# A change to a kernel

A Trainium2 kernel in Tile. Each change is traced through the code before it is run; then its result is given, and at the end why.

## The inputs

From the reference program:

~~~python
D_MODEL = 1024
BATCH = 1
SEQ = 256
DEPTH = 1
CHUNK = 64
MIX_WIDTH = D_MODEL
CONV_WIDTH = MIX_WIDTH // 2
CONV_KSIZE = 31
RW_WIDTH = MIX_WIDTH - CONV_WIDTH
RW_HEAD_DIM = 64
RW_HEADS = RW_WIDTH // RW_HEAD_DIM
LORA_W = 64
LORA_A = 64
LORA_G = 128
RW_PROJ = 3 * RW_WIDTH + LORA_W + LORA_A + LORA_G
IN_PROJ = 2 * CONV_WIDTH + RW_PROJ
PEER_HEADS = 8
PEER_NKEYS = 128
PEER_TOPK = 16
PEER_QDIM = 256
PEER_N_EXPERTS = PEER_NKEYS * PEER_NKEYS
PEER_TOKEN_BLOCK = 128
ALPHA = (2.0 * DEPTH) ** 0.25
BETA = (8.0 * DEPTH) ** -0.25
LN_EPS = 1e-5
GN_EPS = 64e-5
MEM_LEN = 256
HEAD_DIM = 64
EPS = 1e-6
CONV_CH = D_MODEL // 4
MOBA_WIDTH = D_MODEL // 2
N_MOBA_HEADS = MOBA_WIDTH // HEAD_DIM
GLA_WIDTH = D_MODEL // 4
N_GLA_HEADS = 4
GLA_DV = GLA_WIDTH // N_GLA_HEADS
GLA_DK = GLA_DV // 2
GLA_KEY_WIDTH = N_GLA_HEADS * GLA_DK
GLA_GATE_RANK = 16
GLA_GATE_NORMALIZER = 16.0
GLA_CHUNK = 64
MOBA_BLOCK = 256
MOBA_TOPK = 3
MOBA_QCHUNK = 32
CONV_K = 3
N_XATTN_HEADS = 4
def setup_inputs(seed=0):
    out = dict(first_inputs(seed))
    for name, value in second_inputs(seed + 1).items():
        if name != "x":
            out[name + "_2"] = value
    return out
def setup_inputs(seed=0):
    import zlib
    import numpy as np
    out = dict(_drawn_inputs(seed))
    spreads = {}
    factors = {'cond_b': 3.762,
     'conv_b': 6.8,
     'conv_ln_g': 8.0,
     'conv_ln_b': 8.0,
     'rw_w2': 8.0,
     'rw_a0': 8.0,
     'rw_kk': 8.0,
     'rw_ka': 7.241,
     'rw_rk': 3.635,
     'rw_lnx_g': 8.0,
     'rw_lnx_b': 8.0,
     'sc_conv_b_2': 6.086,
     'gla_b_gate_2': 8.0,
     'gla_norm_g_2': 3.992,
     'norm_xattn_g_2': 8.0,
     'norm_mem_g_2': 7.272,
     'ffn_conv_b_2': 23.459,
     'norm_ffn_g_2': 8.0}
    for name, (base, spread) in spreads.items():
        noise = np.random.default_rng([zlib.crc32(name.encode()), seed]).standard_normal(out[name].shape)
        drawn = base * np.exp(spread * noise) if base else spread * noise
        out[name] = __import__('jax').numpy.asarray(drawn.astype(out[name].dtype))
    for name, factor in factors.items():
        out[name] = (out[name] * factor).astype(out[name].dtype)
    return out
~~~

## The kernel

This version passes the check below. Parts that the changes do not touch are left out, as marked.

~~~python
import math
from contextlib import ExitStack
import numpy as np
import concourse.bass as bass
import concourse.tile as tile
from concourse import mybir
from concourse._compat import with_exitstack
F32 = mybir.dt.float32
F32R = mybir.dt.float32r
BF16 = mybir.dt.bfloat16
F16 = mybir.dt.float16
U32 = mybir.dt.uint32
AF = mybir.ActivationFunctionType
OP = mybir.AluOpType
AX = mybir.AxisListType
P = 128
T = 256
D = 1024
KC = 8
ALPHA = 2.0 ** 0.25
LN_EPS = 1e-5
GN_EPS = 64e-5
EPS = 1e-6
RES_EPS = LN_EPS / ALPHA**2
NEXP = 128
NFF = 2752
NZA = 74
NTK = 20
NCAND = 88
UW = 30 + 256 + 1
# ... lines 31 to 37 stand in the diff
    ("final_norm_g_2", 8), ("sc_conv_w_2", 6), ("sc_conv_b_2", 2),
    ("gla_norm_g_2", 1), ("ffn_conv_w_2", 129), ("ffn_conv_b_2", 43),
]
COL0 = {}
_o = 0
for _n, _w in COLS:
    COL0[_n] = _o
    _o += _w
NCOL = _o
C64 = -math.exp(-0.5)
def _consts():
# ... lines 49 to 55 stand in the diff
    tri = np.concatenate([-mid, inc - mid, mid], 1)
    parts["tri_w"] = tri * np.float32(C64)
    parts["tri_g"] = tri / 16.0
    parts["msk"] = np.concatenate([i[:, None] < i[None, :], i[:, None] <= i[None, :]], 1) * 1.0
    parts["hblk"] = (i[:, None] // 32 == np.arange(T)[None, :] // 64) * 1.0
    lv = []
    for n in (1, 2, 4, 8, 16, 32, 64):
        a, b = i[:, None], i[None, :]
        lv.append((a // (2 * n) == b // (2 * n)) & (b % (2 * n) >= n) & (a % (2 * n) < n))
    parts["lvl"] = np.concatenate(lv, 1) * 1.0
    parts["m32"] = (i[:, None] % 32 == np.arange(32)[None, :]) * 1.0
    parts["eps"] = np.broadcast_to(np.array([LN_EPS, GN_EPS, EPS, RES_EPS])[None, :], (P, 4))
    parts["nhalf"] = np.full((P, 1), -0.5)
    parts["iota"] = np.broadcast_to(i[None, :], (P, P)) * 1.0
    parts["iota16"] = np.broadcast_to(np.arange(16)[None, :], (P, 16)) * 1.0
    r16 = np.arange(16)
    parts["start16"] = np.broadcast_to(np.where(r16 < 4, 8 + 8 * r16 - 8 * (r16 == 0), 24 + 4 * r16)[None, :], (P, 16)) * 1.0
    tt = np.concatenate([i, i + P])
# ... lines 74 to 80 stand in the diff
        off[k] = (w, sum(a.shape[1] for a in arrs[w]), v.shape[1])
        arrs[w].append(v.astype(np.float32))
    return off, [np.ascontiguousarray(np.concatenate(a, 1)) for a in arrs]
CONST_OFF, CONST = _consts()
def _col(v):
    v = np.asarray(v).reshape(-1)
    return v.reshape(-1, P).T
def _blocks(w):
    k, n = w.shape
    return np.ascontiguousarray(w.reshape(k // P, P, n // P, P).transpose(2, 1, 0, 3).reshape(n // P, P, k))
# ... lines 91 to 97 stand in the diff
    a["c_row"] = np.ascontiguousarray(np.broadcast_to(i["c"], (P, D)))
    fcw, fcb = i["ffn_conv_w_2"][0], i["ffn_conv_b_2"][0]
    order = np.concatenate([np.arange(0, 21 * P), np.arange(NFF, NFF + 21 * P), np.arange(21 * P, NFF), np.arange(NFF + 21 * P, 2 * NFF)])
    src = {
        "conv_w": np.concatenate([i["conv_w"], np.zeros((1, 512), np.float32)], 0).reshape(8, 4, 4, 4, 32).transpose(2, 3, 0, 1, 4).reshape(-1),
        "sc_conv_w_2": i["sc_conv_w_2"][0].reshape(3, 2, P).transpose(1, 0, 2).reshape(-1),
        "gla_norm_g_2": np.concatenate([i["gla_norm_g_2"][0], i["gla_norm_g_2"][0]]),
        "ffn_conv_w_2": fcw[:, order].reshape(3, 43, P).transpose(1, 0, 2).reshape(-1),
        "ffn_conv_b_2": fcb[order],
    }
    a["cols"] = np.ascontiguousarray(np.concatenate([_col(src.get(n, i[n])) for n, _ in COLS], 1))
    a["consts0"], a["consts1"], a["consts2"], a["consts3"] = CONST
    pairs = [j for b in range(8) for j in (b, 8 + b)] + list(range(16, 48))
    a["cond"] = i["cond_w"].T.reshape(48, P, D)[pairs].transpose(1, 0, 2)
# ... lines 112 to 115 left out
    a["w_in"] = np.concatenate([head.reshape(KC, P, D), _blocks(wr[:, :512]), _blocks(wr[:, 1024:1536])] + cv, 0)
    a["w2"] = np.concatenate([i["rw_w2"], i["rw_w0"][None, :]], 0)
    a["a2"] = np.ascontiguousarray(i["rw_a2"])
    a["g2"] = np.ascontiguousarray(i["rw_g2"])
    a["w_out"] = i["w_out"].reshape(KC, P, D)
    a["wq"] = _blocks(i["peer_wq"])
    a["keys"] = np.ascontiguousarray(np.stack([i["peer_k1"], i["peer_k2"]], 1).transpose(3, 0, 1, 2).reshape(P, 8 * 2 * P))
    u = i["peer_u"].reshape(P, P, KC, P)
    a["u"] = np.ascontiguousarray(u.transpose(1, 3, 2, 0).reshape(NEXP, P, D))
    a["v"] = np.ascontiguousarray(i["peer_v"].reshape(P, P, D).transpose(1, 0, 2))
# ... lines 126 to 129 left out
    a["w_out_2"] = i["w_out_2"][0].reshape(KC, P, D)
    a["xwq"] = _blocks(i["xattn_wq_2"][0])
    a["xwkv"] = _blocks(i["xattn_wkv_2"][0])
    a["xwo"] = np.ascontiguousarray(i["xattn_wo_2"][0].reshape(2, P, D))
    a["w_up"] = _blocks(i["ffn_w_up_2"][0][:, order])
    wd = i["ffn_w_down_2"][0]
    a["w_down"] = np.concatenate([wd, wd[21 * P:]], 0).reshape(22, P, D)
    return {k: np.ascontiguousarray(v) for k, v in a.items()}
# ... lines 138 to 140 left out
def body(ctx: ExitStack, tc: tile.TileContext, A: dict, out: bass.AP):
    nc = tc.nc
    pe, act, dve, pool, sp = nc.tensor, nc.scalar, nc.vector, nc.gpsimd, nc.sync
    cp = ctx.enter_context(tc.tile_pool(name="cp", bufs=1))
    wp = ctx.enter_context(tc.tile_pool(name="wp", bufs=1))
    pp = ctx.enter_context(tc.tile_pool(name="pp", bufs=8, space=bass.MemoryType.PSUM))
    def bank(name="bk"):
        return pp.tile([P, 512], F32, tag="bk", name=name)
    cols = cp.tile([P, NCOL], F32, name="cols")
    cst = [cp.tile(CONST[0].shape, F32, name="cst0"), None, cp.tile(CONST[2].shape, F32, name="cst2"), None]
    def col(name, j=0, n=1):
        o = COL0[name] + j
        return cols[:, o : o + n]
# ... lines 154 to 165 stand in the diff
        t = wp.tile([P, D], F32, tag="wraw", name="wraw", bufs=3)
        sp.dma_start(t, src)
        return t
    def wsplit(raw, sub=None):
        hi = wp.tile([P, D], F32R, tag="whi", name="whi", bufs=3)
        lo = wp.tile([P, D], F32R, tag="wlo", name="wlo", bufs=3)
        act.activation(hi, raw, AF.Copy)
        (sub or dve).tensor_tensor(lo, raw, hi, op=OP.subtract)
        return hi, lo
    def wload(src, sub=None):
        return wsplit(wraw(src), sub)
    def mm3(wh, wl, job):
# ... lines 178 to 193 left out
    def ahead():
        key = next(seq)
        if key:
            n, j = key
            cur.append((key, wload(A[n][j], pool if j % 2 and (n == "wq" and j > 2 or n == "u" and j < 8) else dve)))
# ... lines 199 to 205 left out
    def kjob(acc, ahi, alo, first, last):
        return [(accv(acc, b), ahi, alo, first and b % 2 == 0, last and b % 2 == 1) for b in range(KC)]
# ... lines 208 to 210 left out
    def project_t(n, j, acc, ahi, alo, first, last):
        wh, wl = take((n, j))
        prods = [(k, tb) for tb in range(2) for k in range(3)] if last else [(k, tb) for k in range(3) for tb in range(2)]
        for k, tb in prods:
            z, w = ((ahi, wh), (alo, wh), (ahi, wl))[k]
            for half in range(2):
                pe.matmul(acc[tb][half], z[:, tb * P : (tb + 1) * P], w[:, half * 512 : half * 512 + 512], start=first and k == 0, stop=last and k == 2)
        ahead()
    def mod_row(row, b0, dgs):
        for i in range(2):
            dg = dgs()
            dve.tensor_tensor(dg, ident[:, None, :].to_broadcast([P, 4, P]), mod[:, b0 + 4 * i : b0 + 4 * i + 4, None].to_broadcast([P, 4, P]), op=OP.mult)
            ps = bank()
            pe.matmul(ps, ones, dg.rearrange("p a n -> p (a n)"), start=True, stop=True)
            act.activation(row[:, 512 * i : 512 * i + 512], ps, AF.Copy)
    def tok_add(z, acc, row, x, nm):
        for half in range(2):
            dve.tensor_tensor(z[:, 512 * half : 512 * half + 512], acc[half], row[:, 512 * half : 512 * half + 512], op=OP.mult)
        dve.scalar_tensor_tensor(z, z, 1.0, x, op0=OP.mult, op1=OP.add, accum_out=nm)
        dve.tensor_scalar(nm, nm, -1.0 / D, None, op0=OP.mult)
    def tok_rstd(r, z, nm, eps, junk):
        act.activation(junk, z, AF.Square, bias=nm, accum_out=r)
        dve.tensor_scalar(r, r, 1.0 / D, eps, op0=OP.mult, op1=OP.add)
        pool.tensor_tensor(r, r, con("nhalf"), op=OP.pow)
    def to_feat(h, tb, pst):
        for b in range(KC):
            o = (b % 2) * T + tb * P
            pe.transpose(pst[b // 2][:, o : o + P], h[:, b * P : (b + 1) * P], ident)
    def accv(acc, b):
        return acc[b // 2][:, (b % 2) * T : (b % 2) * T + T]
    def rms_split(x3, gname, hi, lo, sq, b):
        g = col(gname, b)
        act.activation(hi[:, b], x3[:, b], AF.Copy, scale=g)
        dve.scalar_tensor_tensor(lo[:, b], x3[:, b], g, hi[:, b], op0=OP.mult, op1=OP.subtract)
        act.activation(sq[:, b], x3[:, b], AF.Square)
    def rms_scale(sq, rs):
        ps = bank()
        colsum(ps[:, :T], ones, sq, KC)
        rsqrt_(rs, ps[:, :T], 1.0 / D, EPS)
    def evac(dst, ps, rs):
        dve.tensor_tensor(dst, ps, rs, op=OP.mult)
    def hs(h):
        return slice((h % 2) * 64, (h % 2) * 64 + 64)
    def asplit(hi, lo, x):
        act.activation(hi, x, AF.Copy)
        dve.tensor_tensor(lo, x, hi, op=OP.subtract)
    def bc(ap, n):
        return ap[:, None, :].to_broadcast([P, n, ap.shape[-1]])
    EPSC = {LN_EPS: 0, GN_EPS: 1, EPS: 2, RES_EPS: 3}
    def rsqrt_(o, src, scale, eps):
        e = con("eps")[:, EPSC[eps] : EPSC[eps] + 1] if eps else 0.0
        act.activation(o, src, AF.Ln, scale=scale, bias=e)
        act.activation(o, o, AF.Exp, scale=-0.5)
# ... lines 264 to 266 left out
    def layer_norm(pl, x3, xc, sq, n, nm, eps=LN_EPS):
        ps = bank()
        colsum(ps[:, :T], ones, x3, n)
        mean = pl.tile([P, T], F32, tag="ln_mean", name=f"mean_{nm}")
        act.activation(mean, ps[:, :T], AF.Copy, scale=1.0 / (n * P))
        ps2 = bank()
        for b in range(n):
            dve.tensor_tensor(xc[:, b], x3[:, b], mean, op=OP.subtract)
            act.activation(sq[:, b], xc[:, b], AF.Square)
            pe.matmul(ps2[:, :T], ones, sq[:, b], start=b == 0, stop=b == n - 1)
        rstd = pl.tile([P, T], F32, tag="ln_rstd", name=f"rstd_{nm}")
        rsqrt_(rstd, ps2[:, :T], 1.0 / (n * P), eps)
        return rstd
    def modmul(w, b, c_row, junk):
        dve.scalar_tensor_tensor(junk, w, 1.0, c_row, op0=OP.mult, op1=OP.mult, accum_out=mod[:, b : b + 1])
    def modblk(b, c_row, junk):
        modmul(wraw(A["cond"][:, b]), b, c_row, junk)
    def modfin(b0, n, one):
        m = mod[:, b0 : b0 + n]
        if one:
            dve.scalar_tensor_tensor(m, m, 1.0, col("cond_b", b0, n), op0=OP.add, op1=OP.add)
        else:
            dve.tensor_tensor(m, m, col("cond_b", b0, n), op=OP.add)
    dr = ctx.enter_context(tc.tile_pool(name="dr", bufs=1, space=bass.MemoryType.DRAM))
    ug_d = [dr.tile([P, UW], F32, name=f"ug_d{b}") for b in range(4)]
    xk_d = dr.tile([P, 2, T], F32, name="xk_d")
    xv_d = dr.tile([P, 2, T], F32, name="xv_d")
    c0 = ExitStack()
    ph0 = c0.enter_context(tc.tile_pool(name="ph0", bufs=1))
    with ExitStack() as c1:
        pa = c1.enter_context(tc.tile_pool(name="pa", bufs=1))
# ... lines 298 to 305 stand in the diff
        def pair_load():
            k = len(pair)
            src = A["cond"][:, 2 * k : 2 * k + 2]
            if k < 4:
                t = tl([P, 2, D], "cw", ("X1", "X2", "X3", "X4")[k])
                sp.dma_start(t, src)
                pair.append((t[:, 0], t[:, 1]))
            elif k < 6:
                t = cw4[:, 2 * k - 8 : 2 * k - 6]
                sp.dma_start(t, src)
                pair.append((t[:, 0], t[:, 1]))
            else:
                pair.append([tl([P, D], "cw", n) for n in (("rT", "vT"), ("gT", "t1"))[k - 6]])
                for i in range(2):
                    sp.dma_start(pair[k][i], src[:, i])
            if k < 3:
                raws.append(wraw(A["w_in"][k]))
            else:
                raws.append(tl([P, D], "raw", ("ug", "yc", "bon", "vN", "Pf")[k - 3]))
                sp.dma_start(raws[k], A["w_in"][k])
# ... lines 326 to 331 stand in the diff
        g2 = tl([P, 512], "g2")
        zw = tl([P, 512], "zw", "sgt", BF16)
        pool.memset(zw, 0.0)
        def keep_warm(n):
            ps = bank("warm")
# ... lines 337 to 362 stand in the diff
        def mods(b):
            modmul(pair[b][0], b, c_row, junk)
            modmul(pair[b][1], 8 + b, c_row, junk)
            modfin(b, 1, False)
# ... lines 367 to 374 stand in the diff
                mods(b + 1)
            asplit(ahi[:, b], alo[:, b], xc[:, b])
        pool.tensor_scalar(omu, col("mu_shift", 0, 14), -1.0, 1.0, op0=OP.mult, op1=OP.add)
        sp.dma_start(w2, A["w2"])
# ... lines 379 to 384 stand in the diff
        ug = tl([P, 4, UW], "ug")
        yc = tl([P, 4, T], "yc")
        pool.memset(ug[:, :, 0:30], 0.0)
        pool.memset(ug[:, :, UW - 1 :], 0.0)
        def proj(blk):
            ps = bank()
            project("w_in", blk, ps[:, :T], ahi, alo)
            return ps[:, :T]
        def conv_in(b, gate, val):
            sgt = tl([P, T], "sgt")
            act.activation(sgt, gate(), AF.Sigmoid)
            dve.tensor_tensor(ug[:, b, 30 : 30 + T], val(), sgt, op=OP.mult)
            sp.dma_start(ug_d[b], ug[:, b])
            i = len(stack)
            us = cv[:, (i % 2) * UC : (i % 2 + 1) * UC].rearrange("p (q t) -> p q t", q=4)
            for k in range(4):
                sp.dma_start(us[32 * k : 32 * k + 32], ug_d[b].rearrange("(q c) x -> c q x", q=4)[:, :, k : k + 28 + T])
# ... lines 402 to 405 left out
        def conv(b):
            us, wd = stack[b]
            wc = col("conv_w", b * 32, 32)
            pool.tensor_tensor(wd, con("m32")[:, None, :].to_broadcast([P, 32, 32]), wc[:, :, None].to_broadcast([P, 32, 32]), op=OP.mult)
# ... lines 410 to 413 left out
            act.activation(yc[:, b], ps[:, 0:T], AF.Identity, bias=col("conv_b", b))
        def shifted(ps, mu_j, dst):
            act.activation(dst, ps, AF.Copy, scale=omu[:, mu_j : mu_j + 1])
            dve.scalar_tensor_tensor(dst[:, 1:], ps[:, : T - 1], col("mu_shift", mu_j), dst[:, 1:], op0=OP.mult, op1=OP.add)
# ... lines 418 to 426 left out
        wdad = tl([P, T], "wdad")
# ... lines 428 to 440 left out
        def bsum(x3):
            o = [bank(), bank()]
            for j in range(2):
                pe.matmul(o[j], bones, x3[:, 2 * j : 2 * j + 2], start=True, stop=True)
            return o
        R0, V0 = 8, 12
        shifted(accv(acc, 0), 12, wdad)
        for b in range(4):
            shifted(accv(acc, 2 + b), 4 + b, kT[:, b])
        th = tl([65, T], "th")
        dve.memset(th[64:65, :], 1.0)
        act.activation(th[0:64, :], wdad[0:64, :], AF.Tanh)
        conv_in(1, lambda: accv(acc, 6), lambda: accv(acc, 7))
        shifted(accv(acc, 1), 13, gd)
        act.activation(gd, gd, AF.Sigmoid)
        shifted(proj(R0), 0, rT[:, 0])
        for tb in range(2):
# ... lines 458 to 461 left out
        for hp in range(4):
            ps = bank()
            pe.matmul(ps[:, :T], a2[:, hp * P : (hp + 1) * P], wdad, start=True, stop=True)
            act.activation(aT[:, hp], ps[:, :T], AF.Sigmoid, bias=col("rw_a0", hp))
        shifted(proj(R0 + 2), 2, rT[:, 2])
        for hp in range(4):
            act.activation(t1[:, hp], kT[:, hp], AF.Square, scale=col("rw_kk", hp))
# ... lines 469 to 472 left out
        act.activation(t1, t1, AF.Exp, scale=-0.5)
        shifted(proj(R0 + 3), 3, rT[:, 3])
        def decays(hp):
            ps = bank()
            for tb in range(2):
                pe.matmul(ps[:, tb * 130 : tb * 130 + 130], sg[:, tb, hp * P : (hp + 1) * P], con("tri_w"), start=True, stop=True)
            pv = ps[:, 0:260].rearrange("p (t n) -> p t n", t=2)
            act.activation(Pf[:, hp], pv, AF.Exp)
            act.activation(iP[:, hp].rearrange("p (t n) -> p t n", t=2), pv[:, :, 1:129], AF.Exp, scale=-1.0)
# ... lines 482 to 500 left out
        pool.tensor_scalar(oka, col("rw_ka", 0, 4), -1.0, 1.0, op0=OP.mult, op1=OP.add)
        for hp in range(4):
            dve.tensor_scalar(t2[:, hp], aT[:, hp], col("rw_ka", hp), oka[:, hp : hp + 1], op0=OP.mult, op1=OP.add)
# ... lines 504 to 510 left out
        for hp in range(4):
            ps = bank()
            pe.matmul(ps[:, :T], g2[:, hp * P : (hp + 1) * P], gd, start=True, stop=True)
            act.activation(gT[:, hp], ps[:, :T], AF.Copy)
# ... lines 515 to 518 left out
        AB = tl([P, 16, 2, P], "ABt", "AB")
        mskb = con("msk")[:, None, :].to_broadcast([P, 2, 256])
# ... lines 521 to 532 left out
        W = tl([P, 16, P], "W", "X3")
        idb = ident[:, None, :].to_broadcast([P, 4, P])
        offs = {}
        def gsl(g):
            return slice(g * 4, g * 4 + 4)
        def lv_off(li, g):
            off = tl([P, 4, P], "off", bufs=4)
            lv = con("lvl")[:, li * P : li * P + P]
            pool.tensor_tensor(off, AB[:, gsl(g), 0, :], lv[:, None, :].to_broadcast([P, 4, P]), op=OP.mult)
            offs[li, g] = off
        def lv0(g):
            off = offs[0, g]
            dve.tensor_tensor(TT[:, gsl(g)], off, idb, op=OP.add)
            ps = bank()
            for uu in range(4):
                pe.transpose(ps[:, uu * P : (uu + 1) * P], off[:, uu], ident)
            dve.tensor_tensor(TN[:, gsl(g)], r3(ps, 4), idb, op=OP.add)
        def lvW(li, g):
# ... lines 551 to 554 left out
            act.activation(W[:, gsl(g)], r3(ps, 4), AF.Copy)
            if li < 6:
                lv_off(li + 1, g)
        def lvD(li, g):
            if li < 6:
                ps2 = bank()
                for uu in range(4):
                    pe.matmul(ps2[:, uu * P : (uu + 1) * P], TT[:, g * 4 + uu], W[:, g * 4 + uu], start=True, stop=True)
                dve.tensor_tensor(TN[:, gsl(g)], TN[:, gsl(g)], r3(ps2, 4), op=OP.add)
                return
            ps1 = bank()
            for uu in range(4):
                pe.matmul(ps1[:, uu * P : (uu + 1) * P], W[:, g * 4 + uu], TT[:, g * 4 + uu], start=True, stop=True)
            dve.tensor_tensor(TT[:, gsl(g)], TT[:, gsl(g)], r3(ps1, 4), op=OP.add)
        def lvT(li, g):
            ps1 = bank()
            for uu in range(4):
                pe.transpose(ps1[:, uu * P : (uu + 1) * P], TN[:, g * 4 + uu], ident)
            act.activation(TT[:, gsl(g)], r3(ps1, 4), AF.Copy)
# ... lines 574 to 577 left out
        def to_tok(srcs, dst):
            ps = bank()
            for hp in range(4):
                pe.transpose(ps[:, hp * P : (hp + 1) * P], srcs(hp), ident)
            act.activation(dst, ps, AF.Copy)
        def akv(g):
# ... lines 584 to 591 left out
            act.activation(dst, r3(ps[:, 0:256], 4), AF.Copy)
        def side():
# ... lines 594 to 603 left out
            for pr in range(2):
                ps = bank()
                for hp in range(4):
                    pe.transpose(ps[:, hp * P : (hp + 1) * P], AR[:, pr, hp, 1, 0], ident)
                act.activation(RH1.rearrange("p (h r) x n -> p r h x n", r=2)[:, pr, :, 0], ps.rearrange("p (h r n) -> p r h n", h=4, r=2)[:, pr], AF.Copy)
                yield
            for g in range(4):
                akv(g)
                yield
        for u0 in range(0, 16, 4):
            amat(bT, AB, u0)
            lv_off(0, u0 // 4)
        sd = side()
        for g in range(4):
            lv0(g)
            lv_off(1, g)
            if g % 2 == 0:
                conv(3 - g * 3 // 2)
# ... lines 622 to 628 stand in the diff
            if k + 1 < len(todo):
                lvW(*todo[k + 1])
            lvD(li, g)
# ... lines 632 to 640 stand in the diff
                xcc, sqc = tl([P, 4, T], "xcc", "vT"), tl([P, 4, T], "sqc", "ug")
                rstdc = layer_norm(pa, yc, xcc, sqc, 4, "conv")
                ychi, yclo = tl([P, 4, T], "ychi", "yc", F32R), tl([P, 4, T], "yclo", "ug", F32R)
                for b in range(4):
                    dve.tensor_tensor(xcc[:, b], xcc[:, b], rstdc, op=OP.mult)
                    act.activation(xcc[:, b], xcc[:, b], AF.Silu, scale=col("conv_ln_g", b), bias=col("conv_ln_b", b))
                    asplit(ychi[:, b], yclo[:, b], xcc[:, b])
        for b in mrest:
            modblk(b, c_row, junk)
        modfin(16, 8, False)
        dve.tensor_scalar(mod[:, 16:24], mod[:, 16:24], 1.0 / ALPHA, None, op0=OP.mult)
        modfin(24, 8, False)
        modfin(32, 8, True)
        HG = tl([P, 16, 2, 64], "HG", "X4")
        for g in range(4):
# ... lines 656 to 663 left out
            act.activation(dst, r3(ps[:, 0 : 4 * n], 4), AF.Copy)
# ... lines 665 to 667 left out
        ps = bank()
        for hp in range(4):
            o = ps[:, hp * P : (hp + 1) * P]
            s = slice(hp * P, (hp + 1) * P)
            pe.matmul(o, bN[:, s], HG[:, 2 * hp : 2 * hp + 2, 1], start=True, stop=False)
            pe.matmul(o, kN[:, s], vN[:, 0, s], start=False, stop=True)
        for hp in range(4):
            dve.scalar_tensor_tensor(Sb[:, hp], ps[:, hp * P : (hp + 1) * P], psc[:, hp : hp + 1], bones, op0=OP.mult, op1=OP.mult)
        QT = tl([P, 4, P], "QT", "RH1")
        ps = bank()
        for h in range(8):
            pe.matmul(ps[hs(h), (h // 2) * P : (h // 2 + 1) * P], HG[:, 8 + h, 0], AB[:, 8 + h, 1], start=True, stop=True)
        for pr in range(2):
            dve.tensor_tensor(QT[hs(pr)], r3(ps, 4)[hs(pr)], AR[hs(pr), pr, :, 1, 1], op=OP.add)
        yT = tl([P, 4, T], "yT", "rT")
        yT2 = c2(yT)
        for tb in range(2):
            ps = bank()
            for h in range(8):
                u = tb * 8 + h
                o = ps[hs(h), (h // 2) * P : (h // 2 + 1) * P]
                pe.matmul(o, HG[:, u, 1], AB[:, u, 1], start=True, stop=False)
                pe.matmul(o, vN[:, tb, h * 64 : h * 64 + 64], AK[:, u, 1], start=False, stop=True)
            act.activation(yT2[:, :, tb], r3(ps, 4), AF.Copy)
        ps = bank()
        for hp in range(4):
            pe.matmul(ps[:, hp * P : (hp + 1) * P], Sb[:, hp], QT[:, hp], start=True, stop=True)
        dve.tensor_tensor(yT2[:, :, 1], yT2[:, :, 1], r3(ps, 4), op=OP.add)
        acc = [[bank() for _ in range(2)] for _ in range(2)]
        for k in range(2):
            project_t("w_out", k, acc, ychi[:, k], yclo[:, k], k == 0, False)
        rows = [tl([P, D], f"row{i}", t) for i, t in enumerate(("vN", "Pf", "vT"))]
        mod_row(rows[0], 16, lambda: tl([P, 4, P], "dg", "off", bufs=4))
        for i in range(2):
            act.dma_start(rows[1 + i], A["rows"][:, i])
        mn = bsum(yT)
        for j in range(2):
            dve.scalar_tensor_tensor(yT[:, 2 * j : 2 * j + 2], r3(mn[j], 2), -1.0 / 64, yT[:, 2 * j : 2 * j + 2], op0=OP.mult, op1=OP.add)
            act.activation(t1[:, 2 * j : 2 * j + 2], yT[:, 2 * j : 2 * j + 2], AF.Square)
# ... lines 707 to 710 left out
        for j in range(2):
            rsqrt_(t1[:, 2 * j : 2 * j + 2], r3(vr[j], 2), 1.0 / 64, GN_EPS)
        project_t("w_out", 3, acc, ychi[:, 3], yclo[:, 3], False, False)
        for hp in range(4):
            dve.scalar_tensor_tensor(yT[:, hp], yT[:, hp], col("rw_lnx_g", hp), t1[:, hp], op0=OP.mult, op1=OP.mult)
            dve.scalar_tensor_tensor(yT[:, hp], yT[:, hp], col("rw_lnx_b", hp), bon[:, hp], op0=OP.add, op1=OP.add)
# ... lines 717 to 721 left out
        act.dma_start(memT, A["memT"])
        m_s = tl([P, 2, KC, T], "m_s", "AB", F32R)
        msq = tl([P, KC, T], "msq", "X1")
        mrs = tl([P, T], "mrs", "wdad")
# ... lines 726 to 735 left out
        lnb = tl([P, 2, 2, D], "lnb1", "AK")
        z, zu = lnb[:, 0], lnb[:, 1]
        h2 = tl([P, 2, D], "h2", "X2")
        st = tl([P, 4, 2], "st", "oka2")
        for tb in range(2):
            tok_add(z[:, tb], acc[tb], rows[0], xt[:, tb], st[:, 0, tb : tb + 1])
            tok_rstd(st[:, 1, tb : tb + 1], z[:, tb], st[:, 0, tb : tb + 1], RES_EPS, junk)
            dve.scalar_tensor_tensor(zu[:, tb], z[:, tb], st[:, 0, tb : tb + 1], rows[1], op0=OP.add, op1=OP.mult)
        for tb in range(2):
            n2, r2 = st[:, 2, tb : tb + 1], st[:, 3, tb : tb + 1]
            dve.scalar_tensor_tensor(xt[:, tb], zu[:, tb], st[:, 1, tb : tb + 1], rows[2], op0=OP.mult, op1=OP.add, accum_out=n2)
            dve.tensor_scalar(n2, n2, -1.0 / D, None, op0=OP.mult)
            tok_rstd(r2, xt[:, tb], n2, LN_EPS, junk)
            for half in range(2):
                sl = slice(512 * half, 512 * half + 512)
                dve.tensor_scalar(h2[:, tb, sl], xt[:, tb, sl], n2, r2, op0=OP.add, op1=OP.mult)
# ... lines 752 to 756 left out
        for tb in range(2):
            ps = bank()
            for b in range(2):
                pe.transpose(ps[:, b * P : (b + 1) * P], xv[:, b, tb * P : (tb + 1) * P], ident)
            act.activation(xvN[:, tb], ps[:, :T], AF.Copy)
# ... lines 762 to 765 left out
        pst = [bank() for _ in range(4)]
        for tb in range(2):
            to_feat(h2[:, tb], tb, pst)
        for b in range(KC):
            m1, m0 = mod[:, 32 + b : 33 + b], mod[:, 24 + b : 25 + b]
            act.activation(hhi[:, b], accv(pst, b), AF.Identity, scale=m1, bias=m0)
            if b % 3 == 2:
                act.activation(hf[:, b], accv(pst, b), AF.Identity, scale=m1, bias=m0)
            else:
                dve.tensor_scalar(hf[:, b], accv(pst, b), m1, m0, op0=OP.mult, op1=OP.add)
            dve.tensor_tensor(hlo[:, b], hf[:, b], hhi[:, b], op=OP.subtract)
    with ExitStack() as c2:
# ... lines 778 to 782 left out
        pk = ck.enter_context(tc.tile_pool(name="pk", bufs=1))
# ... lines 784 to 786 left out
        for k, n in enumerate(("start16", "iota16")):
            act.activation(tab[:, k], con(n)[:, :, None].to_broadcast([P, 16, 16]), AF.Copy)
# ... lines 789 to 797 left out
        def query(h):
            q = pk.tile([P, 2, T], F32, tag="q", name="q", bufs=2)
            for half in range(2):
                ps = bank()
                project("wq", 2 * h + half, ps[:, :T], hhi, hlo)
                act.activation(q[:, half], ps[:, :T], AF.Copy)
            ky = pk.tile([P, 2, P], F32, tag="ky", name="ky", bufs=2)
            act.dma_start(ky, A["keys"][:, h * 256 : h * 256 + 256])
            ps = bank()
            for tb in range(2):
                for half in range(2):
                    pe.matmul(ps[:, (tb * 2 + half) * P : (tb * 2 + half + 1) * P], q[:, half, tb * P : (tb + 1) * P], ky[:, half], start=True, stop=True)
            s_ = pk.tile([P, 2, 2, P], F32, tag="s_", name="s_", bufs=3)
            act.activation(s_.rearrange("p a b n -> p (a b n)"), ps, AF.Copy)
            stage[h] = s_
        def topk_steps():
            for h in range(8):
                for tb in range(2):
                    for half in range(2):
                        scr = pk.tile([P, P], F32, tag="scr", name="scr", bufs=2)
                        top16(stage[h][:, tb, half], scr, vals[:, tb, half, h], idxs[:, tb, half, h])
                        yield
            for tb in range(2):
# ... lines 821 to 824 left out
                for p0, i0, n, m in ((0, 0, 1, 16), (16, 1, 3, 8), (40, 4, 12, 4)):
                    sh = [P, 8, n, m]
                    o = cand[:, :, p0 : p0 + n * m].rearrange("p h (i j) -> p h i j", j=m)
                    pool.tensor_tensor(o, v1[:, :, i0 : i0 + n, None].to_broadcast(sh), v2[:, :, None, 0:m].to_broadcast(sh), op=OP.add)
# ... lines 829 to 835 left out
                dve.tensor_tensor(ex, sc, sc[:, :, 0:1].to_broadcast([P, 8, 16]), op=OP.subtract)
                act.activation(ex, ex, AF.Exp)
                dve.tensor_reduce(sm, ex, axis=AX.X, op=OP.add)
# ... lines 839 to 843 left out
                msk = pk.tile([P, 8, 16], U32, tag="mskj", name="mskj")
                dve.tensor_scalar(t, pf, 16.0, 2.0, op0=OP.is_ge, op1=OP.mult)
                dve.scalar_tensor_tensor(t, pf, 40.0, t, op0=OP.is_ge, op1=OP.add)
                dve.tensor_scalar(msk, t, -4.0, 15.0, op0=OP.mult, op1=OP.add)
                dve.tensor_tensor(msk, msk, ci, op=OP.bitwise_and)
                jf = pk.tile([P, 8, 16], F16, tag="jf", name="jf")
                dve.tensor_copy(jf, msk)
                yield
                srcs = [ex]
                for half, pos, op in ((0, pf, OP.is_ge), (1, jf, OP.is_equal)):
                    sh = [P, 8, 16, 16]
                    w2 = pk.tile([P, 8, 16, 2], F16, tag="w2", name="w2", bufs=2)
                    if half == 0:
                        dve.tensor_copy(ip[:, :, 1:17], idxs[:, tb, 0])
                        dve.tensor_tensor(w2, ip[:, :, 1:17, None].to_broadcast([P, 8, 16, 2]), ip[:, :, 0:16, None].to_broadcast([P, 8, 16, 2]), op=OP.subtract)
# ... lines 859 to 861 left out
                    dve.tensor_tensor(eq, pos[:, :, None, :].to_broadcast(sh), tab[:, half][:, None].to_broadcast(sh), op=op)
# ... lines 863 to 866 left out
                    for n in (8, 4, 2):
                        dve.tensor_tensor(eq[:, :, 0:n], eq[:, :, 0:n], eq[:, :, n : 2 * n], op=OP.add)
                    dve.tensor_tensor(sel, eq[:, :, 0], eq[:, :, 1], op=OP.add)
                    srcs.append(sel)
                    yield
                for j, sr in enumerate(srcs):
                    ps = bank()
                    pe.transpose(ps[:, :P], sr.rearrange("p h k -> p (h k)"), ident)
                    act.activation(hkT[:, j, tb * P : (tb + 1) * P], ps[:, :P], AF.Copy)
                yield
        steps = topk_steps()
        for h in range(8):
            query(h)
            if h:
                for _ in range(4):
                    next(steps)
        def gate_octet(to, nj):
            sh = [P, 4, P, 2]
            tsl = slice(to * 8, to * 8 + 8)
# ... lines 886 to 893 left out
            for half in range(2):
                ps = bank()
                for tt in range(4):
                    o = ps[:, tt * P : (tt + 1) * P]
                    q, r = 2 * half + tt // 2, tt % 2
# ... lines 899 to 901 left out
                t0 = to * 8 + half * 4
                for zt, b0, b1 in ((ZGa, 0, NZA), (zgb[0], NZA, NEXP)):
# ... lines 904 to 907 left out
                    if m < b1:
                        act.activation(zt[:, m - b0 : b1 - b0, t0 : t0 + 4], gv[:, m:b1], AF.Copy, scale=2.0**-15)
# ... lines 910 to 921 left out
        for jp in range(NTK):
            u_pair(jp, 0)
            for _ in range(2):
                next(steps, None)
        for _ in steps:
# ... lines 927 to 934 left out
        act.activation(ghl[:, 0], hkT[:, 0], AF.Copy, scale=2.0**15)
        dve.scalar_tensor_tensor(ghl[:, 1], hkT[:, 0], 2.0**15, ghl[:, 0], op0=OP.mult, op1=OP.subtract)
        i16 = pg.tile([P, 2, T], F16, name="i16")
        act.activation(i16, hkT[:, 1:3], AF.Copy)
        io2 = pg.tile([P, P, 2], F16, name="io2")
        act.activation(io2, con("iota")[:, :, None].to_broadcast([P, P, 2]), AF.Copy)
# ... lines 941 to 948 left out
        pv = c2.enter_context(tc.tile_pool(name="pv", bufs=1))
        c_row, junk = pv.tile([P, D], F32, tag="c_row2", name="c_row2"), pv.tile([P, D], BF16, tag="junk2", name="junk2")
        act.dma_start(c_row, A["c_row"])
        y2 = [[bank() for _ in range(2)] for _ in range(2)]
        for g in range(NEXP // 4):
            tg = ("X3", "X4")[g % 2]
            zs = ph0.tile([P, 2, 4, T], F32R, tag=tg, name="zs")
            for half in range(2):
                j = 4 * g + 2 * half
                src = ZGa[:, j : j + 2] if j < NZA else ZGb[:, j - NZA : j - NZA + 2]
                asplit(zs[:, 0, 2 * half : 2 * half + 2], zs[:, 1, 2 * half : 2 * half + 2], src)
            if g == 4:
                act.activation(c_row, c_row, AF.Silu)
            if 8 <= g < 16:
                modblk(32 + g, c_row, junk)
# ... lines 964 to 966 left out
            if g == 20:
                modfin(40, 8, False)
                dve.tensor_scalar(mod[:, 40:48], mod[:, 40:48], 1.0 / ALPHA, None, op0=OP.mult)
                mrow = pv.tile([P, D], F32, tag="c_row2", name="mrow")
                mod_row(mrow, 40, lambda: pv.tile([P, 4, P], F32, tag="junk2", name="dg"))
                for i, n in enumerate(("ln2_g", "ln2_b")):
                    pool.tensor_tensor(mod[:, 24 + 8 * i : 32 + 8 * i], col(n, 0, 8), col("norm_mix_g_2", 0, 8), op=OP.mult)
        z = ph0.tile([P, 2, D], F32, tag="X3", name="z2")
        zn = ph0.tile([P, 2, D], F32, tag="X4", name="zn2")
        st = pv.tile([P, 2, 2], F32, name="st2")
        junk = pv.tile([P, D], BF16, tag="junk2", name="junk2")
        pst = [bank() for _ in range(4)]
        for tb in range(2):
            nm, r = st[:, 0, tb : tb + 1], st[:, 1, tb : tb + 1]
            tok_add(z[:, tb], y2[tb], mrow, xt[:, tb], nm)
            tok_rstd(r, z[:, tb], nm, RES_EPS, junk)
            for half in range(2):
                sl = slice(512 * half, 512 * half + 512)
                dve.tensor_scalar(zn[:, tb, sl], z[:, tb, sl], nm, r, op0=OP.add, op1=OP.mult)
            to_feat(zn[:, tb], tb, pst)
        xres = cp.tile([P, KC, T], F32, tag="xt", name="xres")
    c0.close()
    with ExitStack() as c3:
        pb = c3.enter_context(tc.tile_pool(name="pb", bufs=1))
        cst[3] = pb.tile(CONST[3].shape, F32, name="cst3")
        act.dma_start(cst[3], A["consts3"])
# ... lines 993 to 995 left out
        for b in range(KC):
            ps = accv(pst, b)
            act.activation(hi[:, b], ps, AF.Identity, scale=mod[:, 24 + b : 25 + b], bias=mod[:, 32 + b : 33 + b])
            if b % 3 == 2:
                act.activation(xres[:, b], ps, AF.Identity, scale=col("ln2_g", b), bias=col("ln2_b", b))
            else:
                dve.tensor_scalar(xres[:, b], ps, col("ln2_g", b), col("ln2_b", b), op0=OP.mult, op1=OP.add)
            dve.scalar_tensor_tensor(lo[:, b], xres[:, b], col("norm_mix_g_2", b), hi[:, b], op0=OP.mult, op1=OP.subtract)
        for b in range(KC):
            if b % 2:
                pool.tensor_tensor(sq2[:, b], xres[:, b], xres[:, b], op=OP.mult)
            else:
                act.activation(sq2[:, b], xres[:, b], AF.Square)
        pq = [bank()[:, :T] for _ in range(2)]
# ... lines 1010 to 1034 left out
        act.dma_start(gg, A["gg"])
# ... lines 1036 to 1041 left out
        def tok(src, n, dst):
            ps = bank()
            for b in range(n):
                pe.transpose(ps[:, b * P : (b + 1) * P], src(b), ident)
            act.activation(dst, ps[:, : n * P], AF.Copy)
        mvN = t3(2, "mvN", 512)
        S = t3(8, "S", 384)
        rel = con("rel")
        mx, sm = t3(8, "mx", 2), t3(8, "sm", 2)
        HALF = ((0, slice(0, P)), (1, slice(P, 384)))
# ... lines 1052 to 1056 left out
        def mo_s(h):
# ... lines 1058 to 1061 left out
            dve.scalar_tensor_tensor(S[:, h], rel, 2.0 ** -(h + 1), ps[:, 0:384], op0=OP.mult, op1=OP.add)
            for tb, sl in HALF:
                dve.tensor_reduce(mx[:, h, tb : tb + 1], S[:, h, sl], axis=AX.X, op=OP.max, negate=True)
            for tb, sl in HALF:
                act.activation(S[:, h, sl], S[:, h, sl], AF.Exp, bias=mx[:, h, tb : tb + 1], accum_out=sm[:, h, tb : tb + 1])
            dve.reciprocal(sm[:, h], sm[:, h])
            for tb, sl in HALF:
                dve.tensor_scalar(S[:, h, sl], S[:, h, sl], sm[:, h, tb : tb + 1], None, op0=OP.mult)
        def mo_pv(hp):
            po = bank()
            pTs = []
            for h in (2 * hp, 2 * hp + 1):
                ps = bank()
                for j in range(3):
                    pe.transpose(ps[:, j * P : (j + 1) * P], S[:, h, j * P : (j + 1) * P], ident)
                pT = pb.tile([P, 384], F32, tag="pT", name="pT", bufs=2)
                act.activation(pT, ps[:, :384], AF.Copy)
                pTs.append(pT)
            for h, pT in zip((2 * hp, 2 * hp + 1), pTs):
                vs = slice(h * 64, h * 64 + 64)
# ... lines 1082 to 1093 left out
        def gla_decay():
# ... lines 1095 to 1100 left out
            dve.scalar_tensor_tensor(e1, la, 2.0, z, op0=OP.mult, op1=OP.subtract)
            act.activation(e1, e1, AF.Exp)
            act.activation(e1, e1, AF.Ln, bias=1.0)
            dve.tensor_tensor(la, la, e1, op=OP.subtract)
        def gla_qk():
            ps = bank()
            for tb in range(2):
                pe.matmul(ps[:, tb * 130 : tb * 130 + 130], la[:, tb], con("tri_g"), start=True, stop=True)
            pv = ps[:, 0:260].rearrange("p (t n) -> p t n", t=2)
            act.activation(eb, pv, AF.Exp)
            act.activation(kd, pv[:, :, 1:129], AF.Exp, scale=-1.0)
            dve.scalar_tensor_tensor(qd, r3(gq[:, 0], 2), 32.0 ** -0.5, eb[:, :, 1:129], op0=OP.mult, op1=OP.mult)
            dve.tensor_tensor(kd, kd, r3(gk[:, 0], 2), op=OP.mult)
            for h in range(4):
                r = slice(h * 32, h * 32 + 32)
                pool.tensor_copy(r3(kdm[r, h], 2), kd[r])
            dve.tensor_tensor(gsc, eb[:, 0, 128:129], eb[:, 1, 129:130], op=OP.mult)
        def gla_att():
# ... lines 1119 to 1128 left out
            dve.scalar_tensor_tensor(Sg, ps[:, :T], gsc, con("hblk"), op0=OP.mult, op1=OP.mult)
        def gla_out():
# ... lines 1131 to 1135 left out
            act.activation(oT, r3(po, 2), AF.Copy)
# ... lines 1137 to 1139 left out
            dve.tensor_tensor(oT[:, :, P:], oT[:, :, P:], r3(po[:, :T], 2), op=OP.add)
            act.activation(osq, oT, AF.Square)
        def gla_norm():
            ps = bank()
            pe.matmul(ps, bones, osq, start=True, stop=True)
            rsqrt_(osq, r3(ps, 2), 1.0 / 64, EPS)
# ... lines 1146 to 1148 left out
        def sconv():
            dve.tensor_tensor(chh[:, :, 2:], chh[:, :, 2:], cc, op=OP.mult)
            for b in range(2):
                act.activation(cc[:, b], chh[:, b, 0:T], AF.Identity, scale=col("sc_conv_w_2", b * 3), bias=col("sc_conv_b_2", b))
                for j in (1, 2):
                    dve.scalar_tensor_tensor(cc[:, b], chh[:, b, j : j + T], col("sc_conv_w_2", b * 3 + j), cc[:, b], op0=OP.mult, op1=OP.add)
# ... lines 1155 to 1172 left out
        for tb in range(2):
# ... lines 1174 to 1177 left out
        act.activation(go, go, AF.Silu)
# ... lines 1179 to 1191 left out
        acc = [bank() for _ in range(4)]
# ... lines 1193 to 1196 left out
        sq = pb.tile([P, KC, T], F32, tag="b8b", name="sq_xa")
        rs = pb.tile([P, T], F32, tag="rs", name="rs", bufs=2)
        for b in range(KC):
            dve.tensor_tensor(xres[:, b], xres[:, b], accv(acc, b), op=OP.add)
            rms_split(xres, "norm_xattn_g_2", hi, lo, sq, b)
        px = [bank()[:, :T] for _ in range(2)]
        for b in range(2):
            project("xwq", b, px[b], hi, lo)
        rms_scale(sq, rs)
# ... lines 1206 to 1210 left out
        def xa_s(h):
            for tb in range(2):
                ps = bank()
                pe.matmul(ps[:, :T], xq[:, h % 2, h // 2, tb * P : (tb + 1) * P], xk[:, h // 2], start=True, stop=True)
                dve.tensor_reduce(mx2[:, h, tb : tb + 1], ps[:, :T], axis=AX.X, op=OP.max, negate=True)
                act.activation(XS[:, h, tb], ps[:, :T], AF.Exp, bias=mx2[:, h, tb : tb + 1], accum_out=sm2[:, h, tb : tb + 1])
# ... lines 1217 to 1219 left out
        def xa_pv(hp):
            po = bank()
            xps = []
            for h in (2 * hp, 2 * hp + 1):
                xpT = pb.tile([P, 2, T], F32, tag="xpT", name="xpT", bufs=2)
                ps = bank()
                for tb in range(2):
                    for mb in range(2):
                        pe.transpose(ps[:, mb * T + tb * P : mb * T + tb * P + P], XS[:, h, tb, mb * P : (mb + 1) * P], ident)
                act.activation(xpT, r3(ps, 2), AF.Copy)
# ... lines 1230 to 1240 left out
        acc = [bank() for _ in range(4)]
# ... lines 1242 to 1246 left out
        sq = pb.tile([P, KC, T], F32, tag="b8b", name="sq_ffn")
        rs = pb.tile([P, T], F32, tag="rs", name="rs", bufs=2)
        for b in range(KC):
            dve.tensor_tensor(xres[:, b], xres[:, b], accv(acc, b), op=OP.add)
            rms_split(xres, "norm_ffn_g_2", hi, lo, sq, b)
        acc = [bank() for _ in range(4)]
# ... lines 1253 to 1256 left out
        def conv_blk(blk, ps):
# ... lines 1258 to 1261 left out
            act.activation(y_, u_, AF.Identity, scale=w2_, bias=col("ffn_conv_b_2", blk))
# ... lines 1263 to 1296 left out
        sq = pb.tile([P, KC, T], F32, tag="b8b", name="sq_fin")
        ps = bank()
# ... lines 1299 to 1313 left out
def kernel(**inputs):
# ... lines 1315 to 1317 left out
    arrays, A = {}, {}
    for name, a in _host(inputs).items():
        arrays[f"in_{name}_dram"] = a
        A[name] = nc.dram_tensor(f"in_{name}_dram", a.shape, mybir.dt.from_np(a.dtype), kind="ExternalInput").ap()
# ... lines 1322 to 1327 left out
~~~

## The check

Each version is built for the chip and then run in the instruction-level simulator with its race detector on. The run must end, and the outputs must be finite and agree with the reference within bounds. A version can fail by a data race, a semaphore race, a deadlock, NaN or inf, wrong values, a read of memory that it has not written, or a refusal by the build. The simulator fills memory that was never written with NaN and refuses most reads of bytes that still belong to an earlier tile. Tile gives a tile its slot at its first write; tiles of one tag take their slots in the order in which the code first writes them, while other ready work may be reordered; a deadlock over slots is found when the kernel is built.

## Change 1, to the kernel above

~~~diff
--- before.py
+++ after.py
@@ -31,7 +31,7 @@
 W2_ORDER = (0, 4, 1, 5, 2, 6, 3, 7, 24, 19, 18, 8, 9, 10, 11, 20, 21, 22, 23, 14, 15, 16, 17, 12, 13)
 WO2_ORDER = (6, 7, 2, 3, 4, 5, 0, 1)
 COLS = [
-    ("c", 8), ("cond_b", 48), ("mu_shift", 14), ("conv_w", 128), ("conv_b", 4), ("conv_ln_g", 4),
+    ("cond_b", 48), ("mu_shift", 14), ("conv_w", 128), ("conv_b", 4), ("conv_ln_g", 4),
     ("conv_ln_b", 4), ("rw_a0", 4), ("rw_kk", 4), ("rw_ka", 4), ("rw_rk", 4), ("rw_lnx_g", 4),
     ("rw_lnx_b", 4), ("ln1_g", 8), ("ln1_b", 8), ("ln2_g", 8), ("ln2_b", 8),
     ("norm_mix_g_2", 8), ("norm_xattn_g_2", 8), ("norm_mem_g_2", 8), ("norm_ffn_g_2", 8),
@@ -49,7 +49,6 @@
     i = np.arange(P)
     parts = {}
     parts["ident"] = np.eye(P)
-    parts["ones"] = np.ones((P, P))
     parts["bones"] = (i[:, None] // 64 == i[None, :] // 64) * 1.0
     mid = (i[:, None] < 64) * 1.0
     inc = (i[:, None] <= i[None, :]) * 1.0
@@ -74,7 +73,7 @@
     rel = np.arange(T)[None, :] - tt[:, None]
     rel = np.where(rel <= 0, rel, -1.0e9)
     parts["rel"] = np.concatenate([rel[:P, :P], rel[P:]], 1)
-    group = {"ident": 0, "ones": 0, "bones": 0, "eps": 0, "nhalf": 0, "tri_w": 1, "msk": 1, "lvl": 1, "m32": 1, "iota": 2, "iota16": 2, "start16": 2}
+    group = {"ident": 0, "bones": 1, "eps": 0, "nhalf": 0, "tri_w": 1, "msk": 1, "lvl": 1, "m32": 1, "iota": 2, "iota16": 2, "start16": 2}
     off, arrs = {}, ([], [], [], [])
     for k, v in parts.items():
         w = group.get(k, 3)
@@ -91,7 +90,7 @@
 def _host(i):
     i = {k: np.asarray(v) for k, v in i.items()}
     a = {}
-    a["xT"] = np.ascontiguousarray(i["x"][0].T.reshape(KC, P, T).transpose(1, 0, 2))
+    a["c_one"] = np.ascontiguousarray(i["c"].reshape(1, D))
     a["xtok"] = np.ascontiguousarray(i["x"][0].reshape(2, P, D).transpose(1, 0, 2))
     a["rows"] = np.ascontiguousarray(np.broadcast_to(np.concatenate([i["ln1_g"].reshape(-1), i["ln1_b"].reshape(-1)])[None], (P, 2 * D)).reshape(P, 2, D))
     a["memT"] = np.ascontiguousarray(i["mem_2"][0].T.reshape(KC, P, T).transpose(1, 0, 2))
@@ -154,12 +153,14 @@
     def con(name):
         w, o, n = CONST_OFF[name]
         return cst[w][:, o : o + n]
-    xres = cp.tile([P, KC, T], F32, tag="xt", name="xres")
-    for hb in range(2):
-        sp.dma_start(xres[:, 4 * hb : 4 * hb + 4], A["xT"][:, 4 * hb : 4 * hb + 4])
+    xt = cp.tile([P, 2, D], F32, tag="xt", name="xt")
+    for tb in range(2):
+        sp.dma_start(xt[:, tb], A["xtok"][:, tb])
     act.dma_start(cst[0], A["consts0"])
-    act.dma_start(cols, A["cols"])
-    ident, ones, bones = con("ident"), con("ones"), con("bones")
+    act.dma_start(cols[:, 0:62], A["cols"][:, 0:62])
+    ident = con("ident")
+    ones = cp.tile([P, P], F32, name="ones")
+    pool.memset(ones, 1.0)
     mod = cp.tile([P, 48], F32, name="mod")
     omu = cp.tile([P, 14], F32, name="omu")
     def wraw(src):
@@ -298,8 +299,10 @@
         def tl(shape, name, tag=None, dt=F32, bufs=1):
             return (ph0 if tag in ("X3", "X4") else pa).tile(shape, dt, tag=tag or name, name=name, bufs=bufs)
         c_row = tl([P, D], "c_row")
-        sp.dma_start(c_row, A["c_row"])
-        act.activation(c_row, c_row, AF.Silu)
+        cz = tl([P, D], "cz", "AB")
+        dve.memset(cz, 0.0)
+        act.dma_start(cz[0:1, :], A["c_one"])
+        act.activation(cz, cz, AF.Silu)
         junk = tl([P, D], "junk", dt=BF16)
         cw4 = tl([P, 4, D], "cw", "AR")
         pair, raws = [], []
@@ -326,6 +329,7 @@
         for _ in range(KC):
             pair_load()
         cst[1] = tl(CONST[1].shape, "cst1")
+        bones = con("bones")
         w2 = tl([65, 512], "w2")
         a2 = tl([P, 512], "a2")
         pool.memset(a2[0:64, :], 0.0)
@@ -337,26 +341,28 @@
             for _ in range(n):
                 pe.matmul(ps, zw[:, 0:P], zw, start=True, stop=True)
         lnb = tl([P, 2, KC, T], "lnb", "AK")
-        xc, sq = lnb[:, 0], lnb[:, 1]
-        keep_warm(20)
-        dve.tensor_tensor(sq[:, 0:2], xres[:, 0:2], xres[:, 2:4], op=OP.add)
-        dve.tensor_tensor(sq[:, 2:4], xres[:, 4:6], xres[:, 6:8], op=OP.add)
-        dve.tensor_tensor(sq[:, 0:2], sq[:, 0:2], sq[:, 2:4], op=OP.add)
-        xs = tl([P, T], "xs", "wdad")
-        dve.tensor_tensor(xs, sq[:, 0], sq[:, 1], op=OP.add)
-        ps = bank()
-        pe.matmul(ps[:, :T], ones, xs, start=True, stop=True)
-        mean = tl([P, T], "mean_x", "ln_mean")
-        act.activation(mean, ps[:, :T], AF.Copy, scale=1.0 / D)
-        keep_warm(6)
-        ps = bank()
-        for b in range(KC):
-            dve.tensor_tensor(xc[:, b], xres[:, b], mean, op=OP.subtract)
-            act.activation(sq[:, b], xc[:, b], AF.Square)
-            pe.matmul(ps[:, :T], ones, sq[:, b], start=b == 0, stop=b == KC - 1)
-        rstd = tl([P, T], "rstd_x", "ln_rstd")
-        rsqrt_(rstd, ps[:, :T], 1.0 / D, LN_EPS)
-        keep_warm(14)
+        xc = lnb[:, 0]
+        zn, sqj = (lnb[:, i].rearrange("p (a b) t -> p a (b t)", a=2) for i in (1, 0))
+        st = tl([P, 2, 2], "st0")
+        keep_warm(16)
+        for half in range(2):
+            ps = bank()
+            pe.matmul(ps, ones, cz[:, 512 * half : 512 * half + 512], start=True, stop=True)
+            act.activation(c_row[:, 512 * half : 512 * half + 512], ps, AF.Copy)
+        keep_warm(8)
+        pst = [bank() for _ in range(4)]
+        for tb in range(2):
+            nm, r = st[:, 0, tb : tb + 1], st[:, 1, tb : tb + 1]
+            dve.tensor_reduce(nm, xt[:, tb], axis=AX.X, op=OP.add)
+            dve.tensor_scalar(nm, nm, -1.0 / D, None, op0=OP.mult)
+            tok_rstd(r, xt[:, tb], nm, LN_EPS, sqj[:, tb])
+            for half in range(2):
+                sl = slice(512 * half, 512 * half + 512)
+                dve.tensor_scalar(zn[:, tb, sl], xt[:, tb, sl], nm, r, op0=OP.add, op1=OP.mult)
+            for b in range(KC):
+                o = (b % 2) * T + tb * P
+                pe.transpose(pst[b // 2][:, o : o + P], zn[:, tb, b * P : (b + 1) * P], ident)
+            keep_warm(6) if tb == 0 else None
         a_s = tl([P, 2, KC, T], "a_s", "AB", F32R)
         ahi, alo = a_s[:, 0], a_s[:, 1]
         acc = [bank() for _ in range(4)]
@@ -367,8 +373,7 @@
             modfin(8 + b, 1, True)
         mods(0)
         for b in range(KC):
-            dve.tensor_tensor(xc[:, b], xc[:, b], rstd, op=OP.mult)
-            act.activation(xc[:, b], xc[:, b], AF.Identity, scale=mod[:, 8 + b : 9 + b], bias=mod[:, b : b + 1])
+            act.activation(xc[:, b], accv(pst, b), AF.Identity, scale=mod[:, 8 + b : 9 + b], bias=mod[:, b : b + 1])
             for k, (o, x, _, first, last) in enumerate(kjob(acc, xc[:, b], None, b == 0, b == KC - 1)):
                 pe.matmul(o, raws[b][:, k * P : (k + 1) * P], x, start=first, stop=last)
             if b + 1 < KC:
@@ -379,6 +384,7 @@
         sp.dma_start(a2[64:P, :], A["a2"])
         ahead()
         ahead()
+        sp.dma_start(cols[:, 62:], A["cols"][:, 62:])
         sp.dma_start(cst[1], A["consts1"])
         sp.dma_start(g2, A["g2"])
         sp.dma_start(cst[2], A["consts2"])
@@ -622,7 +628,6 @@
         AK = tl([P, 16, 2, P], "AKt", "AK")
         RH1 = tl([P, 8, 2, 64], "RH1")
         mrest = iter(range(16, 40))
-        xt = cp.tile([P, 2, D], F32, tag="xt", name="xt")
         todo = [(li, g) for li in range(1, 7) for g in range(4)]
         lvW(*todo[0])
         for k, (li, g) in enumerate(todo):
@@ -632,9 +637,6 @@
             if 2 <= k < 22:
                 lvT(*todo[k - 2])
             next(sd, None)
-            if k == 12:
-                act.activation(xt[:, 0, 0:1], W[:, g * 4, 0:1], AF.Copy)
-                act.dma_start(xt, A["xtok"])
             act.activation(junk[:, 0:1], W[:, g * 4, 0:1], AF.Copy)
             modblk(next(mrest), c_row, junk)
             if k == 8:
~~~

### Trace

1. Hunks in order.
   - `COLS` loses `("c", 8)`, so every `COL0` offset drops by 8.
   - `ones` leaves `parts`. `bones` moves from group 0 to group 1.
   - `_host` drops `xT` and adds `c_one` [1, 1024].
   - `xt` [P, 2, D], tag "xt" in `cp`, is loaded at the top. `cols` loads 62 columns first. `ones` is a memset tile in `cp`. The early `bones = con("bones")` goes.
   - `cz`, tag "AB", replaces the broadcast load of `c_row`.
   - `bones = con("bones")` follows `cst[1] = tl(...)`.
   - The first layer norm becomes token-major with transposes into four `pst` banks.
   - The modulation loop reads `accv(pst, b)`.
   - `cols[:, 62:]` loads on the sync queue.
   - The late `xt` tile and its DMA go.

2. Columns. The list now starts `cond_b` 0..47 and `mu_shift` 48..61, so the first load covers exactly 62. `modfin` in the loop reads `cond_b`, and `omu` reads `mu_shift`, 14 wide; both are inside. Does anything read beyond 62 before the second load? The printed reads of `conv_w`, `conv_b`, `rw_a0` and later names stand after `sp.dma_start(cols[:, 62:], ...)` in the code, so Tile gives each a wait on that DMA. No printed line asks for column `c`.

3. The row `c`. `dve.memset(cz, 0.0)` writes all 128 partitions, then the DMA writes partition 0, then Silu runs over all of it. Silu of 0 is 0, so `pe.matmul(ps, ones, cz[...])` sums one nonzero row and 127 zeros into every output partition. Halves 0 and 1 each fill 512 fp32 columns, which is one 2 KiB bank. Both halves of `c_row` are written before `mods(0)`. `cz` shares "AB" with `a_s`; its last reader is the half 1 matmul, and `a_s` is first written in `asplit` afterwards, so the slot comes free.

4. Token norm. For tb = 0, `nm` is the row sum times -1/1024, and `tok_rstd` squares `xt + nm` with `accum_out=r`, scales by 1/D, adds `LN_EPS` and raises to -0.5. `nhalf` stays in group 0, which is loaded. GpSimd touches only SBUF there. `sqj` and `xc` are the same bytes, `lnb[:, 0]`; `sqj` is only a write target, and `xc[:, b]` is rewritten later under tracked dependencies. `zn` is `lnb[:, 1]`, disjoint from it. All of this holds for tb = 1 too.

5. Banks. `pst` takes four of eight slots. For b = 0, tb = 1 the column is 128, and for b = 7, tb = 1 it is 256 + 128 = 384, ending at 512. The transposes never accumulate, so the second `first_mm` in a bank loses nothing; the Trainium skill says packed transposes that all set the flag are safe for that reason. `keep_warm(6)` after tb = 0 takes a fifth slot and ends. `acc` then takes four more while `pst` is live: 4 + 4 = 8, once the warm and broadcast banks are drained, and none of those waits on `acc`. The loop opens no other bank in the printed lines. This fits.

6. `xt`. It was formerly a second tile of tag "xt" after `xres`; now it is the first. Its readers are the norm, `tok_add` and the second-stage write of `xt[:, tb]`. The next tile of the tag is `xres` near the end of the second stage, after the last `tok_add`. The order is clean.

7. `ones` sits in `cp`, which stays open for the whole body, so `rms_scale` in the third stage still finds it.

8. `bones`. The tile behind it is now `cst[1] = tl(CONST[1].shape, "cst1")`. With no tag "X3" or "X4", `tl` chooses `pa`, and `pa` was entered through `c1`. Inside `c1` the readers `bsum` and the `Sb` product come after `sp.dma_start(cst[1], A["consts1"])`, so the bytes exist by then.

9. Does any reader of `bones` lie outside `c1`? In the third stage `gla_norm` has `pe.matmul(ps, bones, osq, start=True, stop=True)`. The stack `c1` ends before `with ExitStack() as c2`, and the third stage opens `pb` under `c3`. The name `bones` is one variable of `body`, so the closure still holds the view of the `pa` tile. No diff line rebinds it, and `bones` is in group 1, not in `cst[3]`. Before the change its tile was `cst[0]` in `cp`, open to the end.

10. What the late reader does to slots. A tile's release depends on all its accessors, and these now include the matmul in `gla_norm`. The space of the closed `pa` goes to pools opened after it, among them `pk`, `pg`, `pv` and then `pb`. A tile of these pools laid over the bytes of `cst1` cannot have its slot until `cst1` is released. The release waits for `gla_norm`, and `gla_norm` reads `osq`, written by `act.activation(osq, oT, AF.Square)` from a chain that passes through the whole second stage and `xres`. So the second-stage tiles wait for `cst1`, `cst1` waits for `gla_norm`, and `gla_norm` waits for the second-stage tiles. The cycle has no exit.

11. Alternative reading of the same fault. If closing the pool freed the bytes regardless of the late access, the matmul would read bytes belonging to a later tile, which the simulator would refuse. That would be a bad read rather than a cycle. Since releases are made from all accessors, the cycle comes first, at build.

12. Weighing. The column split, `c_row`, norm, bank count and `xt` move all close. The one fault is certain on every schedule: a tile of a closed pool has a reader two stages later. The forecast is a deadlock over slots found when the kernel is built, with a refused stale read as the nearest other outcome.

Verdict before the run: it deadlocks (chance of passing: 4 in 100).

### Result

The version deadlocked.

~~~text
DeadlockException: Deadlock detected!
Tile whi_2583 (needed by I-2585, InstActivation from kernel.py::173) is waiting for a slot of tag 'whi' (without tag= or offset=, a tile's tag is its name) of pool 'wp' (bufs=3); all of that tag's slots are held by whi_2477, whi_2509, whi_2551.
Tile wraw_2745 (needed by I-2746, InstDMACopy from kernel.py::168) is waiting for a slot of tag 'wraw' (without tag= or offset=, a tile's tag is its name) of pool 'wp' (bufs=3); all of that tag's slots are held by wraw_2581, wraw_2647, wraw_2679.
If the tiles on a line above must be live at the same time, raise bufs= for their tag or give some of them another tag.
  line 1325, in kernel: with tile.TileContext(nc) as tc:
~~~

## Trying a fix

Steps 8 to 10 found it. The message shows downstream waits: whi_2583 (I-2585, `act.activation(hi, raw, AF.Copy)`) behind whi_2477, whi_2509, whi_2551; wraw_2745 (I-2746) behind wraw_2581, wraw_2647, wraw_2679. `bones` needs a tile in `cp`; `cst2`, already there, preserves its late load.

~~~diff
--- before.py
+++ after.py
@@ -74,5 +74,5 @@
     rel = np.where(rel <= 0, rel, -1.0e9)
     parts["rel"] = np.concatenate([rel[:P, :P], rel[P:]], 1)
-    group = {"ident": 0, "bones": 1, "eps": 0, "nhalf": 0, "tri_w": 1, "msk": 1, "lvl": 1, "m32": 1, "iota": 2, "iota16": 2, "start16": 2}
+    group = {"ident": 0, "bones": 2, "eps": 0, "nhalf": 0, "tri_w": 1, "msk": 1, "lvl": 1, "m32": 1, "iota": 2, "iota16": 2, "start16": 2}
     off, arrs = {}, ([], [], [], [])
     for k, v in parts.items():
~~~

`gla_norm` then reads `cst2` in `cp`, open to the end, so `cst1` is released within the first stage. The printed readers of `bones` follow `sp.dma_start(cst[2], A["consts2"])`. The 512 bytes per partition return to `cp`, whose constants, `ones` included, total what they did before the change. The remaining risk is a second fault hidden by the deadlock, such as a value or race in the new norm; the traced steps make that unlikely. Chance of passing: 88 in 100.

The patched version passed the check.

The run confirms that `bones` in `cst[2]` closes the deadlock and that it hid no second fault from this check; the patched version was not run on a chip. The patch cures the fault. It gives up `bones` arriving with `cst[1]`: its readers now wait for `consts2`, queued behind `g2`. Group 0 would also serve, at the cost of a larger early load. That the message shows "downstream waits" is an inference; it does not name `cst1`.

## Why change 1 failed

The deciding rule is Tile's: a tile is released only after all its accessors, and closing its pool does not cut off a later one. It comes into play because the Python name `bones` outlives the stack `c1`, while the tile behind it belongs to `pa`. Before the change `bones` lay in `cst[0]`, a tile of `cp`, which stays open for the whole body.

On a chip. The build stops while the instructions are being ordered, so no program exists and nothing reaches a chip.

The trace in hindsight. The forecast was right. One detail in step 6 is false: the instruction that writes `xt[:, tb]` is listed among the readers as a second-stage write, but it stands under `c1`, before `with ExitStack() as c2`; the slot order that step 6 concludes still holds. Steps 8 and 9 decided it and hold, as does step 10 in that the release of `cst1` waits for `gla_norm`. The patched version differs from the failing one only in the group of `bones`, so its pass bears them out.

Step 10 rested on a guess in placing the later pools over the bytes of `cst1`; the opening of `pg` is not printed, and the message names `whi` and `wraw` instead. Step 11's doubt is settled: the build reported a deadlock, not a refused read. The conclusions of steps 2 to 7 (62 columns, 4 + 4 = 8 banks, the new `xt`) are borne out, since the patched version keeps those lines and passes.

To carry over. When a constant moves to a tile of a shorter-lived pool, list every use of its Python name, including helpers called in later stages, and check that none comes after that pool closes. When a slot deadlock names weight-pipeline tags, look for a late reader of a closed pool's tile before raising `bufs`.
